# A change to a kernel

A Trainium2 kernel in Tile for eight cores. Each change is traced through the code before it is run; then its result is given, and at the end why.

## The inputs

From the reference program:

~~~python
D_MODEL = 1024
BATCH = 1
SEQ = 256
DEPTH = 1
CHUNK = 64
N_LEFT_CHUNKS = 8
BAND = (N_LEFT_CHUNKS + 1) * CHUNK
ATT_HEADS = 8
HEAD_DIM = 64
ATT_WIDTH = ATT_HEADS * HEAD_DIM
MAX_REL = 128
SGU_BLOCK = 128
SGU_GROUPS = 8
SGU_WIDTH = 512
SGU_GROUP_DIM = SGU_WIDTH // SGU_GROUPS
IN_WIDTH = 3 * ATT_WIDTH + 2 * SGU_WIDTH
N_BRANCHES = 2
N_EXPERTS = 32
TOP_K = 4
D_EXPERT = D_MODEL
SWIGLU_LIMIT = 7.0
SWIGLU_ALPHA = 1.702
EXPERT_BLOCK = 256
N_MOD = 6
EPS = 1e-6
kernel_name = "hybrid_chunk_attn_gmlp_moe_block"
_drawn_inputs = setup_float32
def setup_float32(seed: int = 0) -> dict:
    key = jax.random.key(0)
    ks = jax.random.split(key, 26)
    L, D = DEPTH, D_MODEL
    def nrm(k, shape, scale):
        return jax.random.normal(k, shape, jnp.float32) * scale
    return {
        "x": nrm(ks[0], (BATCH, SEQ, D), 1.0),
        "c": nrm(ks[1], (BATCH, D), 1.0),
        "w_ada": nrm(ks[2], (L, D, N_MOD * D), D ** -0.5),
        "b_ada": nrm(ks[3], (L, N_MOD * D), 0.02),
        "g_pre_mix": 1.0 + nrm(ks[4], (L, D), 0.05),
        "g_post_mix": 1.0 + nrm(ks[5], (L, D), 0.05),
        "w_in": nrm(ks[6], (L, D, IN_WIDTH), D ** -0.5),
        "rel_bias": nrm(ks[7], (L, ATT_HEADS, 2 * MAX_REL + 1), 0.5),
        "sgu_ln_g": 1.0 + nrm(ks[8], (L, SGU_WIDTH), 0.05),
        "sgu_ln_b": nrm(ks[9], (L, SGU_WIDTH), 0.02),
        "w_spatial": nrm(ks[10], (L, SGU_GROUPS, SGU_BLOCK, SGU_BLOCK), 0.5 * SGU_BLOCK ** -0.5),
        "b_spatial": 1.0 + nrm(ks[11], (L, SGU_GROUPS, SGU_BLOCK), 0.1),
        "w_branch_a": nrm(ks[12], (L, ATT_WIDTH, D), ATT_WIDTH ** -0.5),
        "w_branch_b": nrm(ks[13], (L, SGU_WIDTH, D), SGU_WIDTH ** -0.5),
        "w_gate": nrm(ks[14], (L, D, N_BRANCHES * D), D ** -0.5),
        "b_gate": nrm(ks[15], (L, N_BRANCHES * D), 0.02),
        "w_out": nrm(ks[16], (L, D, D), D ** -0.5),
        "g_pre_ffn": 1.0 + nrm(ks[17], (L, D), 0.05),
        "g_post_ffn": 1.0 + nrm(ks[18], (L, D), 0.05),
        "w_router": nrm(ks[19], (L, D, N_EXPERTS), D ** -0.5),
        "b_router": nrm(ks[20], (L, N_EXPERTS), 0.01),
        "w_gate_up": nrm(ks[21], (L, N_EXPERTS, D, 2 * D_EXPERT), D ** -0.5),
        "b_gate_up": nrm(ks[22], (L, N_EXPERTS, 2 * D_EXPERT), 0.02),
        "w_down": nrm(ks[23], (L, N_EXPERTS, D_EXPERT, D), D_EXPERT ** -0.5),
        "b_down": nrm(ks[24], (L, N_EXPERTS, D), 0.02),
    }
def setup_float32(seed=0):
    import zlib
    import numpy as np
    out = dict(_drawn_inputs(seed))
    spreads = {}
    factors = {'b_gate': 4.127, 'b_gate_up': 6.096, 'b_down': 8.0, 'sgu_ln_g': 3.2, 'sgu_ln_b': 3.494}
    for name, (base, spread) in spreads.items():
        noise = np.random.default_rng([zlib.crc32(name.encode()), seed]).standard_normal(out[name].shape)
        drawn = base * np.exp(spread * noise) if base else spread * noise
        out[name] = __import__('jax').numpy.asarray(drawn.astype(out[name].dtype))
    for name, factor in factors.items():
        out[name] = (out[name] * factor).astype(out[name].dtype)
    return out
def setup_inputs():
    return {k: jnp.asarray(v).astype(jnp.bfloat16) for k, v in setup_float32(0).items()}
~~~

## The kernel

This version passes the check below. Parts that the changes do not touch are left out, as marked.

~~~python
import concourse.bass as bass
import concourse.dve_ops as dve_ops
import concourse.tile as tile
from concourse import mybir
BF = mybir.dt.bfloat16
F16 = mybir.dt.float16
F32 = mybir.dt.float32
I32 = mybir.dt.int32
AF = mybir.ActivationFunctionType
ALU = mybir.AluOpType
AX = mybir.AxisListType
PE = mybir.EngineType.PE
# ... lines 13 to 19 left out
NE = 4
WBUFS = 27
R2 = 0.7071067811865476
ALPHA = 1.702
def input_shard_spec():
    return {
        "w_ada": (None, None, ALL8),
        "b_ada": (None, ALL8),
        "w_in": (None, ALL8, None),
        "rel_bias": (None, ALL8, None),
        "sgu_ln_g": (None, ALL8),
        "sgu_ln_b": (None, ALL8),
        "w_spatial": (None, ALL8, None, None),
        "b_spatial": (None, ALL8, None),
        "w_branch_a": (None, None, ALL8),
        "w_branch_b": (None, None, ALL8),
        "w_out": (None, ALL8, None),
        "w_gate_up": (None, ALL8, None, None),
        "b_gate_up": (None, ALL8, None),
        "w_down": (None, ALL8, None, None),
        "b_down": (None, ALL8, None),
    }
def kernel(tc: tile.TileContext, ins: dict, outs: list) -> None:
    nc = tc.nc
    out = outs[0]
    with (
        tc.sbuf_pool(name="const", bufs=1) as cp,
        tc.sbuf_pool(name="wts", bufs=WBUFS) as wp,
        tc.manual_schedule(engines={PE, DVE, ACT, POOL, SP}),
    ):
        _body(tc, nc, ins, out, cp, wp)
def _body(tc, nc, ins, out, cp, wp):
    work = tc.sbuf_pool(name="work", bufs=1, reuse_waits="tile")
    sp = work.__enter__()
    mm = nc.tensor.matmul
    act = nc.scalar.activation
    ts = nc.vector.tensor_scalar
    tt = nc.vector.tensor_tensor
    stt = nc.vector.scalar_tensor_tensor
    modall = cp.tile([128, 8, 6], F32, name="modall")
    w_in = cp.tile([128, 8, 5, 64], BF, name="w_in")
    statall = cp.tile([128, 8, 4], F32, name="statall")
    yall = cp.tile([128, 8, 256], F16, name="yall")
    recv1 = [cp.tile([128, 2, 512], F16, name=f"recv1_{i}") for i in range(2)]
    h2all = cp.tile([128, 2, 1024], F16, name="h2all")
    mr = cp.tile([128, 2, NE], BF, name="mr")
# ... lines 66 to 139 stand in the diff
            units.append(("g", e, fc))
            units.append(("l", e, fc))
        for dc in range(4):
            units.append(("d", e, dc))
    wtile = {}
    def load_unit(i):
        kind, e, c = units[i]
        t = wp.tile([128, 8, 256], BF, name="wu")
        if kind == "d":
            src = ins["w_down"][0, e, :, c * 256 : (c + 1) * 256]
        else:
            o = 1024 if kind == "l" else 0
            src = ins["w_gate_up"][0, e, :, o + c * 256 : o + (c + 1) * 256]
        src = src.rearrange("(k p) c -> p k c", p=128)
        for j in range(4):
            nc.sync.dma_start(out=t[:, 2 * j : 2 * j + 2, :], in_=src[:, 2 * j : 2 * j + 2, :])
        wtile[units[i]] = t
    loaded = [0]
    def load_next():
# ... lines 159 to 166 stand in the diff
    flip = cp.tile([128, 128], BF, name="flip")
    nc.gpsimd.memset(flip[:], 0.0)
    nc.gpsimd.affine_select(out=flip[:], in_=flip[:], compare_op=ALU.not_equal, fill=1.0, base=-127, pattern=[[1, 128]], channel_multiplier=1)
    umask = cp.tile([128, 128], BF, name="umask")
    nc.gpsimd.memset(umask[:], 1.0)
    nc.gpsimd.affine_select(out=umask[:], in_=umask[:], compare_op=ALU.is_gt, fill=0.0, base=0, pattern=[[1, 128]], channel_multiplier=-1)
    iota = cp.tile([128, 256], BF, name="iota")
    nc.gpsimd.iota(iota[:], pattern=[[1, 256]], base=0, channel_multiplier=0, allow_small_or_imprecise_dtypes=True)
    mhalf = cp.tile([128, 2], F32, name="mhalf")
    nc.vector.memset(mhalf[:], -0.5)
    onesb = cp.tile([128, 128], BF, name="onesb")
    nc.vector.memset(onesb[:], 1.0)
    mrow = cp.tile([1, 2, 128], BF, name="mrow")
# ... lines 180 to 182 left out
    idb = cp.tile([128, 128], BF, name="idb")
    nc.vector.tensor_copy(idb[:], idf[:])
    idh = cp.tile([128, 128], F16, name="idh")
    nc.vector.tensor_copy(idh[:], idf[:])
    gsum = cp.tile([128, 4, 32], F32, name="gsum")
    selh = cp.tile([128, 2, 2, 16], F16, name="selh")
    selv = sp.tile([32, 4, 2, 4, 32], F16, name="selv")
    tmp32 = sp.tile([128, 32], F32, name="tmp32")
    tmp16 = sp.tile([128, 16], F32, name="tmp16")
    def constants():
        nc.vector.tensor_reduce(out=tmp32[:], in_=idf[:].rearrange("p (q t) -> p t q", q=4), axis=AX.X, op=ALU.add)
        ts(gsum[:], tmp32[:].unsqueeze(1).to_broadcast([128, 4, 32]), 1.0 / 1024, None, ALU.mult)
        nc.vector.tensor_reduce(out=tmp16[:], in_=idf[:].rearrange("p (r t) -> p t r", r=8), axis=AX.X, op=ALU.add)
# ... lines 196 to 198 left out
        for hc in range(2):
            src = idh[0:32, 0:32].rearrange("m (v q h) -> m h v q", v=4, q=4)[:, hc]
            nc.vector.tensor_copy(selv[:, :, hc], src.unsqueeze(3).to_broadcast([32, 4, 4, 32]))
    with tc.collective(
        replica_groups=RG,
        shared_outs=[modall[:], w_in[:], statall[:], yall[:], h2all[:], mr[:], gr[:], outall[:]] + [r[:] for r in recv1] + [r[:] for r in recv2],
        sems=13,
    ) as cc:
        s_mod, s_win, s_stat, s_y, s_r1, s_h2, s_m, s_g, s_out = cc.sems[0:9]
        s_r2 = cc.sems[9:13]
# ... lines 209 to 214 stand in the diff
            stt(sqj[:, 1, :], x[:, 1, :], 1.0, x[:, 1, :], ALU.mult, ALU.mult, accum_out=ssx[:, 1:2])
# ... lines 216 to 235 stand in the diff
            def mod_mm(j2):
                for j in (2 * j2, 2 * j2 + 1):
                    for k in range(8):
                        mm(pm[:, j, :], lhsT=w_ada[j2][:, k, (j % 2) * 128 : (j % 2) * 128 + 128], rhs=cact[:, k, :], start=k == 0, stop=k == 7)
            def x_tr(h):
                for k in range(8):
                    nc.tensor.transpose(xt[k // 4][:, k % 4, h * 128 : (h + 1) * 128], xs[:, h, k * 128 : (k + 1) * 128], idh[:])
# ... lines 243 to 248 left out
            tt(modc[:], pm[:, :, 0], vc[:, 8:14], ALU.add)
            tt(modc[:], modc[:], pm[:, :, 1], ALU.add)
            inc = cc.remote_dma_broadcast_einops(modall[:], modc[:], remote_sem=s_mod, repeat="R p f -> S p R f")
            cc.wait_inc(s_mod, inc, acquire=[modall[:]])
            wsend = sp.tile([128, 8, 5, 64], BF, name="wsend")
            nc.vector.tensor_copy(wsend[:, :, 0:3, :], wrow[:, 0:3].rearrange("p j s c -> p s j c"))
# ... lines 255 to 273 stand in the diff
            hT = sp.tile([128, 8, 256], F16, name="hT")
            for k in range(8):
                src = xt[k // 4][:, k % 4, :]
                if k % 2 == 0:
# ... lines 278 to 292 stand in the diff
                    mm(pvz[h][:], lhsT=hT[:, k, h * 128 : (h + 1) * 128], rhs=w_in[:, k, 2:5:2, :], start=k == 0, stop=k == 7)
            ev = sp.tile([128, 2, 64], F32, name="ev")
            gv = sp.tile([128, 2, 64], F32, name="gv")
            stat = sp.tile([128, 4], F32, name="stat")
            sqv = sp.tile([128, 64], F32, name="sqv")
            v_sb = sp.tile([128, 2, 64], F16, name="v_sb")
            for h in range(2):
                act(ev[:, h, :], pvz[h][:, 1, :], AF.Erf, scale=R2)
                stt(gv[:, h, :], ev[:, h, :], 1.0, pvz[h][:, 1, :], ALU.add, ALU.mult, accum_out=stat[:, h : h + 1])
            for h in range(2):
                act(sqv[:], gv[:, h, :], AF.Square, accum_out=stat[:, 2 + h : 3 + h])
            inc = cc.remote_dma_broadcast_einops(statall[:], stat[:], remote_sem=s_stat, repeat="R p f -> S p R f")
            cc.wait_inc(s_stat, inc, acquire=[statall[:]])
            pqk = ps([128, 256])
            for k in range(8):
                mm(pqk[:], lhsT=w_in[:, k, 0:2, :], rhs=hT[:, k, :], start=k == 0, stop=k == 7)
            qT = sp.tile([64, 256], F16, name="qT")
# ... lines 310 to 320 stand in the diff
                o = sc[:, off : off + 128]
                mm(o, lhsT=hk[:, hi, :], rhs=flip[:], start=True, stop=False)
# ... lines 323 to 328 stand in the diff
            pn = sp.tile([128, 384], F16, name="pn")
            spans = ((0, 128), (128, 384))
# ... lines 331 to 352 stand in the diff
            ts(mu[:], ssum[:], 1.0 / 512, None, ALU.mult)
            var = sp.tile([128, 2], F32, name="var")
            tt(var[:], mu[:, 0:2], mu[:, 0:2], ALU.mult)
# ... lines 356 to 398 stand in the diff
            pba = ps([128, 256])
            pbb = ps([128, 256])
            for r in range(8):
                mm(pba[:], lhsT=w_br[0:64, r, :], rhs=yall[0:64, r, :], start=r == 0, stop=r == 7)
                mm(pbb[:], lhsT=w_br[64:128, r, :], rhs=yall[64:128, r, :], start=r == 0, stop=r == 7)
            ma = sp.tile([128, 256], F32, name="ma")
            mb = sp.tile([128, 256], F32, name="mb")
            tt(ma[:], gate[:, 0, :], pba[:], ALU.mult)
            tt(mb[:], gate[:, 1, :], pbb[:], ALU.mult)
            mg = sp.tile([128, 2, 8, 16], F16, name="mg")
            tok = "p (s h t) -> p s h t"
            tt(mg[:].rearrange("p h s t -> p s h t"), ma[:].rearrange(tok, s=8, h=2), mb[:].rearrange(tok, s=8, h=2), ALU.add)
            yp = [sp.tile([128, 2, 512], F16, name=f"yp{n}") for n in range(2)]
            inc = 0
            for n in range(2):
                for h in range(2):
                    py = ps([128, 512])
                    mm(py[:], lhsT=mg[:, h, :, :], rhs=w_o[:, n * 512 : (n + 1) * 512], start=True, stop=True)
                    if h == 0:
                        nc.vector.tensor_copy(yp[n][:, h, :], py[:])
                    else:
                        act(yp[n][:, h, :], py[:], AF.Identity)
                inc += cc.remote_dma_broadcast_einops(recv1[n][:], yp[n][:], remote_sem=s_r1, rearrange="R (S t) h c -> S (R t) h c")
            cc.wait_inc(s_r1, inc, acquire=[r[:] for r in recv1])
            tp2 = ps([128, 64], BF)
            nc.tensor.transpose(tp2[:], v2[:], idb[0:64, 0:64])
# ... lines 425 to 430 stand in the diff
                    mm(pyo[q * 32 : (q + 1) * 32, :], lhsT=selh[:, h, :, :], rhs=recv1[q // 2][:, h, (q % 2) * 256 : (q % 2) * 256 + 256],
                       start=h == 0, stop=h == 1, tile_position=(0, q * 32))
            t1 = sp.tile([128, 256], F32, name="t1")
            act(jk[0][:], pyo[:], AF.Square, accum_out=st4[:, 0:1])
            tt(t1[:], pyo[:], gg1[:], ALU.mult)
            stt(jk[1][:], t1[:], 2.0, xo[:], ALU.mult, ALU.mult, accum_out=st4[:, 1:2])
            act(jk[0][:], t1[:], AF.Square, accum_out=st4[:, 2:3])
            pst = ps([128, 4])
            mm(pst[:], lhsT=gsum[:].rearrange("p a b -> p (a b)"), rhs=st4[:], start=True, stop=True)
# ... lines 440 to 442 left out
            ts(r1[:], pst[:, 0:1], EPS, None, ALU.add)
            nc.gpsimd.tensor_tensor(r1[:], r1[:], mhalf[:, 0:1], ALU.pow)
            nc.vector.tensor_copy(s4[:], pst[:])
            stt(r2[:], s4[:, 2:3], r1[:], s4[:, 1:2], ALU.mult, ALU.add)
            stt(r2[:], r2[:], r1[:], s4[:, 3:4], ALU.mult, ALU.add)
            ts(r2[:], r2[:], 0.0, EPS, ALU.max, ALU.add)
            nc.gpsimd.tensor_tensor(r2[:], r2[:], mhalf[:, 0:1], ALU.pow)
            x1 = cp.tile([128, 256], F32, name="x1")
            stt(x1[:], t1[:], r1[:], xo[:], ALU.mult, ALU.add)
            h2f = sp.tile([128, 256], F32, name="h2f")
            stt(h2f[:], x1[:], r2[:], aa2[:], ALU.mult, ALU.mult)
            tt(h2f[:], h2f[:], bb2[:], ALU.add)
            h2h = sp.tile([128, 2, 256], F16, name="h2h")
            nc.vector.tensor_copy(h2h[:, 0, :], h2f[:])
            tt(h2h[:, 1, :], h2f[:], h2h[:, 0, :], ALU.subtract)
            p2 = [ps([32, 2, 256]) for _ in range(2)]
            for q in range(4):
                mm(p2[q // 2][:, q % 2, :], lhsT=idh[:, q * 32 : (q + 1) * 32], rhs=h2h[:, 0, :], start=True, stop=True)
# ... lines 461 to 472 stand in the diff
            cc.wait_inc(s_h2, inc, acquire=[h2all[:]])
# ... lines 474 to 480 stand in the diff
            msk = sp.tile([32, 32], BF, name="msk")
            ts(msk[:], pl[:], m8[:, 3:4], None, ALU.is_ge)
            inc = 0
            for h in range(2):
                inc += cc.remote_dma_broadcast_einops(mr[:, h, :], msk[h * 16 : (h + 1) * 16, :], remote_sem=s_m, rearrange="R t (S e) -> S (R t) e")
            cc.wait_inc(s_m, inc, acquire=[mr[:]])
            dl = sp.tile([32, 32], F32, name="dl")
            ts(dl[:], pl[:], m8[:, 0:1], None, ALU.subtract)
            sa = sp.tile([32, 32], F32, name="sa")
            sb = sp.tile([32, 32], F32, name="sb")
            act(sa[:], dl[:], AF.Sigmoid)
            act(sb[:], dl[:], AF.Sigmoid, scale=-1.0)
            nc.vector.reciprocal(sb[:], sb[:])
            tt(sa[:], sa[:], sb[:], ALU.mult)
            gs = sp.tile([32, 1], F32, name="gs")
            G = sp.tile([32, 32], F32, name="G")
            stt(G[:], msk[:], 1.0, sa[:], ALU.mult, ALU.mult, accum_out=gs[:])
            nc.vector.reciprocal(gs[:], gs[:])
            ts(G[:], G[:], gs[:], None, ALU.mult)
# ... lines 500 to 503 left out
            mkf = cp.tile([128, 2, NE], F32, name="mkf")
            nc.vector.tensor_copy(mkf[:], mr[:])
            pd = ps([128, 3, NE])
            mm(pd[:, 2, :], lhsT=onesb[:], rhs=mr[:, 0, :], start=True, stop=False)
            mm(pd[:, 2, :], lhsT=onesb[:], rhs=mr[:, 1, :], start=False, stop=True)
            mm(pd[:, 0, :], lhsT=umask[:], rhs=mr[:, 0, :], start=True, stop=True)
            mm(pd[:, 1, :], lhsT=umask[:], rhs=mr[:, 1, :], start=True, stop=False)
            mm(pd[:, 1, :], lhsT=onesb[:], rhs=mr[:, 0, :], start=False, stop=True)
            cnt = cp.tile([128, NE], I32, name="cnt")
            ts(cnt[:], pd[:, 2, :], 1.0, None, ALU.max)
            pos = cp.tile([128, 2, NE], F32, name="pos")
# ... lines 515 to 518 left out
            oh = mp.tile([128, NE, 2, 256], BF, name="oh")
            ohg = mp.tile([128, NE, 2, 256], BF, name="ohg")
            ohT = mp.tile([128, NE, 2, 256], BF, name="ohT")
# ... lines 522 to 526 left out
        yp2 = [mp.tile([128, 2, 256], F16, name=f"yp2_{q}") for q in range(4)]
        ysum = mp.tile([128, 2, 1024], F16, name="ysum")
        grb = mp.tile([128, 2, NE], BF, name="grb")
        grT = mp.tile([NE, 2, 128], BF, name="grT")
# ... lines 531 to 534 left out
        def registers(e):
            n = nc.values_load(cnt[0:1, e : e + 1], engines=(PE, DVE, ACT), min_val=1, max_val=256,
                               skip_runtime_bounds_check_because="a count of 256 tokens, clamped to at least 1")
            n1 = ((n - 1) >> 7) * 255 + 1
            for en in (nc.tensor, nc.vector, nc.scalar):
                a, b, c = (en.shape_register(3 * e + i) for i in range(3))
                en.move_shape([a, b, c], [[(1, n)], [(1, n), (256, 2)], [(1, n1)]])
                for i, r in enumerate((a, b, c)):
                    sr[i, e, en.engine] = r
        def dy(i, ap, e, en):
            return ap.shape_from_register(sr[i, e, en])
        def onehots(e):
            for h in range(2):
                ts(oh[:, e, h, :], iota[:], pos[:, h, e : e + 1], mkf[:, h, e : e + 1], ALU.is_equal, ALU.mult)
        def gated(e):
            for h in range(2):
                nc.gpsimd.tensor_scalar(ohg[:, e, h, :], iota[:], pos[:, h, e : e + 1], gr[:, h, e : e + 1], ALU.is_equal, ALU.mult)
        def gather(e):
            X = xg[e % 2]
            for kb in range(4):
                pg = pq.tile([128, 2, 256], F32, name="pq")
                for k2 in range(2):
                    k = kb * 2 + k2
                    for h in range(2):
                        mm(dy(0, pg[:, k2, :], e, PE), lhsT=h2all[:, h, k * 128 : (k + 1) * 128], rhs=dy(0, oh[:, e, h, :], e, PE), start=h == 0, stop=h == 1)
                if kb % 2 == 0:
                    nc.vector.tensor_copy(dy(1, X[:, kb * 2 : kb * 2 + 2, :], e, DVE), dy(1, pg[:], e, DVE))
                else:
                    act(dy(1, X[:, kb * 2 : kb * 2 + 2, :], e, ACT), dy(1, pg[:], e, ACT), AF.Identity)
        def product(e, fc):
            A, i = av[e % 2], fc % 2
            ts(dy(1, l1[i][:], e, DVE), dy(1, l1[i][:], e, DVE), 8.0 / ALPHA, -6.0 / ALPHA, ALU.min, ALU.max)
            for ft in range(2):
                nc.vector.custom_op(dve_ops.TENSOR_MUL_SAT, out=dy(0, A[:, fc * 2 + ft, :], e, DVE), in0=dy(0, g1[i][:, ft, :], e, DVE), in1=dy(0, l1[i][:, ft, :], e, DVE), s0=3e38, s1=-3e38)
        def gate_up(e):
            X = xg[e % 2]
            for fc in range(4):
                wg_, wl_ = wtile["g", e, fc], wtile["l", e, fc]
                i = fc % 2
                pg = pq.tile([128, 2, 256], F32, name="pq")
                pl_ = pq.tile([128, 2, 256], F32, name="pq")
                for ft in range(2):
                    f = fc * 2 + ft
                    for k in range(8):
                        mm(dy(0, pg[:, ft, :], e, PE), lhsT=wg_[:, k, ft * 128 : (ft + 1) * 128], rhs=dy(0, X[:, k, :], e, PE), start=k == 0, stop=k == 7)
                    ts(dy(0, g1[i][:, ft, :], e, DVE), dy(0, pg[:, ft, :], e, DVE), bgu[:, e, f : f + 1], 7.0, ALU.add, ALU.min)
                for ft in range(2):
                    f = fc * 2 + ft
                    for k in range(8):
                        mm(dy(0, pl_[:, ft, :], e, PE), lhsT=wl_[:, k, ft * 128 : (ft + 1) * 128], rhs=dy(0, X[:, k, :], e, PE), start=k == 0, stop=k == 7)
                    act(dy(0, l1[i][:, ft, :], e, ACT), dy(0, pl_[:, ft, :], e, ACT), AF.Identity, bias=bgu[:, e, 8 + f : 9 + f], scale=1.0 / ALPHA)
                    if ft == 0:
                        act(dy(1, g1[i][:], e, ACT), dy(1, g1[i][:], e, ACT), AF.Silu, scale=ALPHA)
                load_next()
                load_next()
# ... lines 590 to 592 left out
        def transposed(e):
            po = pq.tile([128, 2, 2, 128], BF, name="pq")
            for s in range(2):
                for h in range(2):
                    nc.tensor.transpose(po[:, s, h, :], ohg[:, e, h, s * 128 : (s + 1) * 128], idb[:])
            nc.vector.tensor_copy(ohT[:, e, :, :], po[:].rearrange("p s h t -> p s (h t)"))
        def acc(h, dc, last):
            if last:
                return pacc[h][dc % 2][:, 0:256]
            return pacc[h][dc // 2][:, (dc % 2) * 256 : (dc % 2) * 256 + 256]
# ... lines 603 to 609 stand in the diff
                    for h in range(2):
                        mm(acc(h, dc, last), lhsT=idh[:], rhs=ysum[:, h, c0:c1], start=True, stop=False)
                py = pq.tile([128, 2, 256], F32, name="pq")
                for f in range(8):
                    mm(py[:, 0, :], lhsT=A[:, f, 0:128], rhs=wd[:, f, :], start=f == 0, stop=f == 7)
                for f in range(8):
                    mm(dy(2, py[:, 1, :], e, PE), lhsT=A[:, f, 128:256], rhs=dy(2, wd[:, f, :], e, PE), start=f == 0, stop=f == 7)
# ... lines 617 to 626 stand in the diff
                        else:
                            act(yp2[dc][:, h, :], o, AF.Identity)
                if e == NE - 2 and dc % 2 == 1:
                    nc.vector.tensor_copy(ysum[:, 0, c0 - 256 : c1], pacc[0][dc // 2][:])
                    act(ysum[:, 1, c0 - 256 : c1], pacc[1][dc // 2][:], AF.Identity)
# ... lines 632 to 637 stand in the diff
            registers(0)
            gather(0)
            for e in range(NE):
                gated(e)
            for e in range(NE):
                if e + 1 < NE:
                    onehots(e + 1)
                gate_up(e)
                if e == 0:
                    nc.vector.tensor_copy(grb[:], gr[:])
                    pgt = pq.tile([NE, 2, 128], BF, name="pq")
                    for h in range(2):
                        nc.tensor.transpose(pgt[:, h, :], grb[:, h, :], idb[:])
                    nc.vector.tensor_copy(grT[:], pgt[:])
                    for h in range(2):
                        for d in range(2):
                            mm(pacc[h][d][:], lhsT=grT[:, h, :], rhs=bd[:, d * 512 : (d + 1) * 512], start=True, stop=False)
                transposed(e)
                if e + 1 < NE:
# ... lines 657 to 659 left out
        with tc.psum_pool(name="psl", bufs=1, reuse_waits="tile") as pz:
            pyo = pz.tile([128, 256], F32, name="pyo2")
            for q in range(4):
                for h in range(2):
                    mm(pyo[q * 32 : (q + 1) * 32, :], lhsT=selh[:, h, :, :], rhs=recv2[q][:, h, :], start=h == 0, stop=h == 1, tile_position=(0, q * 32))
# ... lines 665 to 667 left out
            pr = pz.tile([128, 1], F32, name="pr2")
            mm(pr[:], lhsT=gsum[:].rearrange("p a b -> p (a b)"), rhs=s[:], start=True, stop=True)
            r = mp.tile([128, 1], F32, name="fr")
            ts(r[:], pr[:], EPS, None, ALU.add)
            nc.gpsimd.tensor_tensor(r[:], r[:], mhalf[:, 0:1], ALU.pow)
            o = mp.tile([128, 256], F32, name="fo")
            stt(o[:], pyo[:], r[:], gg2[:], ALU.mult, ALU.mult)
            ob = mp.tile([128, 256], BF, name="fob")
            tt(ob[:], o[:], x1[:], ALU.add)
# ... lines 677 to 683 left out
~~~

## The check

Each version is built for the chip and then run in the instruction-level simulator with its race detector on. The run must end, and the outputs must be finite and agree with the reference within bounds. A version can fail by a data race, a semaphore race, a deadlock, NaN or inf, wrong values, a read of memory that it has not written, or a refusal by the build. The simulator fills memory that was never written with NaN and refuses most reads of bytes that still belong to an earlier tile. Tile gives a tile its slot at its first write; tiles of one tag take their slots in the order in which the code first writes them, while other ready work may be reordered; a deadlock over slots is found when the kernel is built. The race detector takes semaphore waits and drains, with what follows from them, as order. Queue order serves between TensorE's matmuls and transposes, except in the row-tile case below; on another engine it does not order a compute instruction's write after an earlier compute instruction's read, whatever the distance. It also counts as data races, when nothing orders them, two engines on one PSUM bank and 32-partition quadrant, reads included; two matmuls from different row tiles of one tiling mode into one bank and quadrant; and two Pool instructions in which different Q7 cores both read or both write the same 16 partitions, the cores being counted from each operand's start partition. A wait on an engine's compute instruction covers its earlier compute instructions. Most reads of SBUF or PSUM bytes last written under another tensor's name are refused, padding included.

## Change 1, to the kernel above

~~~diff
--- before.py
+++ after.py
@@ -66,74 +66,84 @@
     gr = cp.tile([128, 2, NE], F32, name="gr")
     recv2 = [cp.tile([128, 2, 256], F16, name=f"recv2_{q}") for q in range(4)]
     outall = cp.tile([128, 8, 256], BF, name="outall")
-    v1 = cp.tile([48, 128], BF, name="v1")
     vec = lambda n: ins[n].rearrange("o (k p) -> (o k) p", p=128)
+    v1 = sp.tile([22, 128], BF, name="v1")
+    vb = sp.tile([26, 128], BF, name="vb")
     x = sp.tile([128, 2, 1024], BF, name="x")
     xv = ins["x"].rearrange("o (h p) d -> p (o h) d", p=128)
     wav = ins["w_ada"].rearrange("o (k p) c -> p (o k) c", p=128)
     w_ada = [wp.tile([128, 8, 256], BF, name="wu") for _ in range(3)]
     relr = sp.tile([1, 384], BF, name="relr")
     rb = ins["rel_bias"]
-    def load_ada(j):
-        for k in (0, 4):
-            nc.sync.dma_start(out=w_ada[j][:, k : k + 4, :], in_=wav[:, k : k + 4, j * 256 : (j + 1) * 256])
+    wrow = sp.tile([128, 5, 8, 64], BF, name="wrow")
+    wsp = sp.tile([128, 128], BF, name="wsp")
+    bsp = sp.tile([1, 128], BF, name="bsp")
+    lnb = sp.tile([128, 64], BF, name="lnb")
+    lngc = sp.tile([128, 1], BF, name="lngc")
+    ext = nc.dram_tensor("relext", [1, 384], BF)
+    hk = sp.tile([128, 2, 128], BF, name="hk")
+    w_g = wp.tile([128, 8, 2, 128], BF, name="wu")
+    w_bo = wp.tile([128, 2, 1024], BF, name="wu")
+    w_br = w_bo[:, 0, :].rearrange("p (r c) -> p r c", r=8)
+    w_o = w_bo[:, 1, :]
+    xo = cp.tile([128, 256], BF, name="xo")
+    w_r = cp.tile([128, 4, 2, 32], BF, name="w_r")
+    b_r = cp.tile([1, 32], BF, name="b_r")
+    v2 = cp.tile([64, 128], BF, name="v2")
+    bd = cp.tile([NE, 1024], BF, name="bd")
+    def hankel(base_ap):
+        return bass.AP(base_ap.tensor, base_ap.offset, [[1, 128], [1, 128]])
+    def ld(out_, in_):
+        nc.sync.dma_start(out=out_, in_=in_)
+    def load_ada(j, k):
+        ld(w_ada[j][:, k : k + 4, :], wav[:, k : k + 4, j * 256 : (j + 1) * 256])
     nc.scalar.dma_start(out=v1[0:8, :], in_=vec("c"))
-    nc.sync.dma_start(out=x[:, 0, :], in_=xv[:, 0, :])
-    nc.sync.dma_start(out=x[:, 1, :], in_=xv[:, 1, :])
-    load_ada(0)
+    nc.scalar.dma_start(out=relr[:, 0:128], in_=rb[0, :, 129:257])
     nc.scalar.dma_start(out=v1[8:14, :], in_=vec("b_ada"))
     nc.scalar.dma_start(out=v1[14:22, :], in_=vec("g_pre_mix"))
-    nc.scalar.dma_start(out=v1[24:32, :], in_=vec("g_post_mix"))
-    nc.scalar.dma_start(out=v1[32:40, :], in_=vec("g_pre_ffn"))
-    nc.scalar.dma_start(out=v1[40:48, :], in_=vec("g_post_ffn"))
+    ld(x[:, 0, :], xv[:, 0, :])
+    ld(x[:, 1, :], xv[:, 1, :])
+    load_ada(0, 0)
+    load_ada(0, 4)
+    load_ada(1, 0)
+    load_ada(1, 4)
     pid = nc.sync.partition_id()
     bgv = ins["b_gate"].rearrange("o (h s p) -> (o h) s p", h=2, s=8)
-    nc.sync.dma_start(out=v1[22:24, :], in_=bgv[:, bass.ds(pid, 1), :].rearrange("h s p -> (h s) p"))
-    load_ada(1)
-    load_ada(2)
-    nc.sync.dma_start(out=relr[:, 0:128], in_=rb[0, :, 129:257])
-    wrow = sp.tile([128, 5, 8, 64], BF, name="wrow")
-    for a, b in ((0, 3), (3, 5)):
-        nc.sync.dma_start(out=wrow[:, a:b].rearrange("p j s c -> p (j s c)"), in_=ins["w_in"][0, :, a * 512 : b * 512])
-    wsp = sp.tile([128, 128], BF, name="wsp")
-    nc.sync.dma_start(out=wsp[:], in_=ins["w_spatial"].rearrange("o g t s -> (o g t) s"))
-    bsp = sp.tile([1, 128], BF, name="bsp")
-    nc.sync.dma_start(out=bsp[:], in_=ins["b_spatial"].rearrange("o g t -> (o g) t"))
-    lnb = sp.tile([128, 64], BF, name="lnb")
-    nc.sync.dma_start(out=lnb[:], in_=ins["sgu_ln_b"][:, :].to_broadcast([128, 64]))
-    lngc = sp.tile([128, 1], BF, name="lngc")
-    nc.sync.dma_start(out=lngc[64:128, :], in_=ins["sgu_ln_g"].rearrange("o (c u) -> (o c) u", u=1))
-    ext = nc.dram_tensor("relext", [1, 384], BF)
-    hk = sp.tile([128, 2, 128], BF, name="hk")
-    def hankel(base_ap):
-        return bass.AP(base_ap.tensor, base_ap.offset, [[1, 128], [1, 128]])
-    nc.sync.dma_start(out=hk[:, 0, :], in_=hankel(rb[0, :, 1:129]))
-    w_g = wp.tile([128, 8, 2, 128], BF, name="wu")
     wgv = ins["w_gate"].rearrange("o (k p) (h s c) -> p (o k) h s c", p=128, h=2, s=8)
-    nc.vector.memset(relr[:, 128:384], 0.0)
-    nc.vector.tensor_scalar(relr[:, 128:384], relr[:, 128:384], 1.0, relr[:, 127:128], ALU.mult, ALU.add)
-    nc.sync.dma_start(out=ext[:, :], in_=relr[:])
+    xov = ins["x"].rearrange("o (s t) (q c) -> (o s) q t c", s=8, q=4)
+    load_ada(2, 0)
+    load_ada(2, 4)
+    ld(vb[0:2, :], bgv[:, bass.ds(pid, 1), :].rearrange("h s p -> (h s) p"))
+    ld(wrow[:, 0:3].rearrange("p j s c -> p (j s c)"), ins["w_in"][0, :, 0:1536])
+    ld(wsp[:], ins["w_spatial"].rearrange("o g t s -> (o g t) s"))
+    ld(wrow[:, 3:5].rearrange("p j s c -> p (j s c)"), ins["w_in"][0, :, 1536:2560])
+    ld(hk[:, 0, :], hankel(rb[0, :, 1:129]))
+    ld(ext[:, :], relr[:])
     for h in range(2):
-        nc.sync.dma_start(out=w_g[:, :, h, :], in_=wgv[:, :, h, bass.ds(pid, 1), :].rearrange("p k s c -> p k (s c)"))
-    w_bo = wp.tile([128, 2, 1024], BF, name="wu")
-    w_br = w_bo[:, 0, :].rearrange("p (r c) -> p r c", r=8)
-    nc.sync.dma_start(out=hk[:, 1, :], in_=hankel(ext[0:1, 0:128]))
-    nc.sync.dma_start(out=w_br[0:64], in_=ins["w_branch_a"].rearrange("o (h d) c -> d (o h) c", d=64))
-    nc.sync.dma_start(out=w_br[64:128], in_=ins["w_branch_b"].rearrange("o (h d) c -> d (o h) c", d=64))
-    w_o = w_bo[:, 1, :]
-    nc.sync.dma_start(out=w_o, in_=ins["w_out"].rearrange("o k c -> (o k) c"))
-    xo = cp.tile([128, 256], BF, name="xo")
-    xov = ins["x"].rearrange("o (s t) (q c) -> (o s) q t c", s=8, q=4)
-    for q in range(4):
-        nc.sync.dma_start(out=xo[q * 32 : (q + 1) * 32, :], in_=xov[bass.ds(pid, 1), q, :, :].rearrange("o t c -> (o t) c"))
-    w_r = cp.tile([128, 8, 32], BF, name="w_r")
-    nc.sync.dma_start(out=w_r[:], in_=ins["w_router"].rearrange("o (k p) e -> p (o k) e", p=128))
-    b_r = cp.tile([1, 32], BF, name="b_r")
-    nc.sync.dma_start(out=b_r[:], in_=ins["b_router"][:, :])
-    v2 = cp.tile([64, 128], BF, name="v2")
-    nc.sync.dma_start(out=v2[:], in_=ins["b_gate_up"].rearrange("o e (m p) -> (o e m) p", p=128))
-    bd = cp.tile([NE, 1024], BF, name="bd")
-    nc.sync.dma_start(out=bd[:], in_=ins["b_down"].rearrange("o e d -> (o e) d"))
+        for k in (0, 4):
+            ld(w_g[:, k : k + 4, h, :], wgv[:, k : k + 4, h, bass.ds(pid, 1), :].rearrange("p k s c -> p k (s c)"))
+            if h == 0 and k == 0:
+                ld(hk[:, 1, :], hankel(ext[0:1, 0:128]))
+                ld(lnb[:], ins["sgu_ln_b"][:, :].to_broadcast([128, 64]))
+            elif h == 0:
+                ld(bsp[:], ins["b_spatial"].rearrange("o g t -> (o g) t"))
+                ld(lngc[64:128, :], ins["sgu_ln_g"].rearrange("o (c u) -> (o c) u", u=1))
+            elif k == 0:
+                ld(vb[2:10, :], vec("g_post_mix"))
+            else:
+                ld(vb[10:18, :], vec("g_pre_ffn"))
+    ld(w_br[0:64], ins["w_branch_a"].rearrange("o (h d) c -> d (o h) c", d=64))
+    ld(vb[18:26, :], vec("g_post_ffn"))
+    ld(w_br[64:128], ins["w_branch_b"].rearrange("o (h d) c -> d (o h) c", d=64))
+    ld(w_o, ins["w_out"].rearrange("o k c -> (o k) c"))
+    late = [
+        lambda: [ld(xo[q * 32 : (q + 1) * 32, :], xov[bass.ds(pid, 1), q, :, :].rearrange("o t c -> (o t) c")) for q in range(2)],
+        lambda: [ld(xo[q * 32 : (q + 1) * 32, :], xov[bass.ds(pid, 1), q, :, :].rearrange("o t c -> (o t) c")) for q in range(2, 4)],
+        lambda: ld(w_r[:], ins["w_router"].rearrange("o (q p h) e -> p (o q) h e", q=4, h=2)),
+        lambda: ld(b_r[:], ins["b_router"][:, :]),
+        lambda: ld(v2[:], ins["b_gate_up"].rearrange("o e (m p) -> (o e m) p", p=128)),
+        lambda: ld(bd[:], ins["b_down"].rearrange("o e d -> (o e) d")),
+    ]
     units = []
     for e in range(NE):
         for fc in range(4):
@@ -159,8 +169,10 @@
         if loaded[0] < len(units):
             load_unit(loaded[0])
             loaded[0] += 1
-    for _ in range(WBUFS - 5):
+    for i in range(WBUFS - 5):
         load_next()
+        if i < len(late):
+            late[i]()
     idf = cp.tile([128, 128], F32, name="idf")
     nc.gpsimd.memset(idf[:], 0.0)
     nc.gpsimd.affine_select(out=idf[:], in_=idf[:], compare_op=ALU.not_equal, fill=1.0, base=0, pattern=[[-1, 128]], channel_multiplier=1)
@@ -209,6 +221,12 @@
         with tc.psum_pool(name="psf", bufs=8) as pp:
             def ps(shape, dt=F32):
                 return pp.tile(shape, dt, name="pf")
+            tp = ps([128, 22], BF)
+            nc.tensor.transpose(tp[:], v1[:], idb[0:22, 0:22])
+            vc = cp.tile([128, 22], F32, name="vc")
+            sc_ = sp.tile([128, 8], F32, name="sc_")
+            cf = sp.tile([128, 8], F32, name="cf")
+            cact = sp.tile([128, 8, 2], F16, name="cact")
             ssx = sp.tile([128, 2], F32, name="ssx")
             sqj = sp.tile([128, 2, 1024], BF, name="sqj")
             act(sqj[:, 0, :], x[:, 0, :], AF.Square, accum_out=ssx[:, 0:1])
@@ -216,20 +234,15 @@
             rx = sp.tile([128, 2], F32, name="rx")
             ts(rx[:], ssx[:], 1.0 / 1024, EPS, ALU.mult, ALU.add)
             nc.gpsimd.tensor_tensor(rx[:], rx[:], mhalf[:], ALU.pow)
-            tp = ps([128, 48], BF)
-            nc.tensor.transpose(tp[:], v1[:], idb[0:48, 0:48])
-            vc = cp.tile([128, 48], F32, name="vc")
             nc.vector.tensor_copy(vc[:], tp[:])
-            sc_ = sp.tile([128, 8], F32, name="sc_")
             act(sc_[:], vc[:, 0:8], AF.Sigmoid)
-            cf = sp.tile([128, 8], F32, name="cf")
-            tt(cf[:], sc_[:], vc[:, 0:8], ALU.mult)
-            cact = sp.tile([128, 8, 2], F16, name="cact")
-            nc.vector.tensor_copy(cact[:, :, 0], cf[:])
-            tt(cact[:, :, 1], cf[:], cact[:, :, 0], ALU.subtract)
             xs = sp.tile([128, 2, 1024], F16, name="xs")
             ts(xs[:, 0, :], x[:, 0, :], rx[:, 0:1], None, ALU.mult)
             act(xs[:, 1, :], x[:, 1, :], AF.Identity, scale=rx[:, 1:2])
+            tt(cf[:], sc_[:], vc[:, 0:8], ALU.mult)
+            nc.vector.tensor_copy(cact[:, :, 0], cf[:])
+            tt(cact[:, :, 1], cf[:], cact[:, :, 0], ALU.subtract)
+            ts(relr[:, 128:384], onesb[0:1, :].unsqueeze(1).to_broadcast([1, 2, 128]), relr[:, 127:128], None, ALU.mult)
             constants()
             xt = [ps([128, 4, 256], F16) for _ in range(2)]
             pm = ps([128, 6, 2])
@@ -255,19 +268,6 @@
             nc.vector.tensor_copy(wsend[:, :, 3:5, :], wrow[:, 3:5].rearrange("p j s c -> p s j c"))
             inc = cc.remote_dma_broadcast_einops(w_in[:].rearrange("p r j c -> p r (j c)"), wsend[:].rearrange("p s j c -> p s (j c)"), remote_sem=s_win, rearrange="R p S f -> S p R f")
             cc.wait_inc(s_win, inc, acquire=[w_in[:]])
-            wm = sp.tile([128, 128], BF, name="wm")
-            nc.gpsimd.affine_select(out=wm[:], in_=wsp[:], compare_op=ALU.is_ge, fill=0.0, base=0, pattern=[[-1, 128]], channel_multiplier=1)
-            pw = ps([128, 128], BF)
-            nc.tensor.transpose(pw[:], wm[:], idb[:])
-            wmT = sp.tile([128, 128], F16, name="wmT")
-            nc.vector.tensor_copy(wmT[:], pw[:])
-            pq_ = ps([128, 128])
-            mm(pq_[64:128, :], lhsT=lnb[:], rhs=wmT[:], start=True, stop=False)
-            mm(pq_[64:128, :], lhsT=onesb[0:1, 0:64], rhs=bsp[:], start=False, stop=True)
-            Q = sp.tile([128, 128], F32, name="Q")
-            ts(Q[64:128, :], pq_[64:128, :], 0.5, None, ALU.mult)
-            lngh = sp.tile([128, 1], F32, name="lngh")
-            ts(lngh[64:128, :], lngc[64:128, :], 0.5, None, ALU.mult)
             mod = modall[:].rearrange("p r f -> p (r f)")
             mA = sp.tile([128, 8], F32, name="mA")
             stt(mA[:], mod[:, 8:16], 1.0, vc[:, 14:22], ALU.add, ALU.mult)
@@ -278,15 +278,6 @@
                     ts(hT[:, k, :], src, mA[:, k : k + 1], mod[:, k : k + 1], ALU.mult, ALU.add)
                 else:
                     act(hT[:, k, :], src, AF.Identity, bias=mod[:, k : k + 1], scale=mA[:, k : k + 1])
-            bco = cp.tile([128, 4, 8], F32, name="bco")
-            tt(bco[:, 0, :], mod[:, 16:24], vc[:, 24:32], ALU.mult)
-            stt(bco[:, 1, :], mod[:, 32:40], 1.0, vc[:, 32:40], ALU.add, ALU.mult)
-            nc.vector.tensor_copy(bco[:, 2, :], mod[:, 24:32])
-            tt(bco[:, 3, :], mod[:, 40:48], vc[:, 40:48], ALU.mult)
-            bcw = sp.tile([128, 2, 32], F16, name="bcw")
-            bcv = bco[:].rearrange("p a b -> p (a b)")
-            nc.vector.tensor_copy(bcw[:, 0, :], bcv)
-            tt(bcw[:, 1, :], bcv, bcw[:, 0, :], ALU.subtract)
             pvz = [ps([128, 2, 64]) for _ in range(2)]
             for h in range(2):
                 for k in range(8):
@@ -310,11 +301,10 @@
             kT = sp.tile([64, 256], F16, name="kT")
             ts(qT[:], pqk[0:64, :], 0.125, None, ALU.mult)
             act(kT[:], pqk[64:128, :], AF.Identity)
-            pu = ps([128, 256])
-            for k in range(8):
-                mm(pu[64:128, :], lhsT=w_in[:, k, 3, :], rhs=hT[:, k, :], start=k == 0, stop=k == 7)
-            eu = sp.tile([128, 256], F32, name="eu")
-            act(eu[64:128, :], pu[64:128, :], AF.Erf, scale=R2)
+            for h in range(2):
+                act(v_sb[:, h, :], pvz[h][:, 0, :], AF.Identity)
+            wm = sp.tile([128, 128], BF, name="wm")
+            nc.gpsimd.affine_select(out=wm[:], in_=wsp[:], compare_op=ALU.is_ge, fill=0.0, base=0, pattern=[[-1, 128]], channel_multiplier=1)
             sc = ps([128, 384])
             blocks = ((0, 0, 0, 0, True), (128, 1, 0, 1, False), (256, 1, 1, 0, True))
             for off, qt, kt, hi, diag in blocks:
@@ -323,6 +313,17 @@
                 if diag:
                     mm(o, lhsT=mrow[:, 0, :], rhs=mrow[:, 1, :], start=False, stop=False)
                 mm(o, lhsT=qT[:, qt * 128 : (qt + 1) * 128], rhs=kT[:, kt * 128 : (kt + 1) * 128], start=False, stop=True)
+            pw = ps([128, 128], BF)
+            nc.tensor.transpose(pw[:], wm[:], idb[:])
+            wmT = sp.tile([128, 128], F16, name="wmT")
+            nc.vector.tensor_copy(wmT[:], pw[:])
+            pu = ps([128, 256])
+            for k in range(8):
+                mm(pu[64:128, :], lhsT=w_in[:, k, 3, :], rhs=hT[:, k, :], start=k == 0, stop=k == 7)
+            pq_ = ps([128, 128])
+            mm(pq_[64:128, :], lhsT=lnb[:], rhs=wmT[:], start=True, stop=False)
+            mm(pq_[64:128, :], lhsT=onesb[0:1, 0:64], rhs=bsp[:], start=False, stop=True)
+            eu = sp.tile([128, 256], F32, name="eu")
             nmx = sp.tile([128, 2], F32, name="nmx")
             sme = sp.tile([128, 2], F32, name="sme")
             pe_ = sp.tile([128, 384], F32, name="pe_")
@@ -331,22 +332,7 @@
             for i, (a, b) in enumerate(spans):
                 nc.vector.tensor_reduce(out=nmx[:, i : i + 1], in_=sc[:, a:b], axis=AX.X, op=ALU.max, negate=True)
                 act(pe_[:, a:b], sc[:, a:b], AF.Exp, bias=nmx[:, i : i + 1], accum_out=sme[:, i : i + 1])
-            gu = sp.tile([128, 256], F32, name="gu")
-            stt(gu[64:128, :], eu[64:128, :], 1.0, pu[64:128, :], ALU.add, ALU.mult)
-            for i, (a, b) in enumerate(spans):
-                nc.vector.reciprocal(sme[:, i : i + 1], sme[:, i : i + 1])
-                ts(pn[:, a:b], pe_[:, a:b], sme[:, i : i + 1], None, ALU.mult)
-            gate = sp.tile([128, 2, 256], F32, name="gate")
-            pgs = []
-            for i in range(2):
-                pg = ps([128, 256])
-                for k in range(8):
-                    mm(pg[:], lhsT=w_g[:, k, i, :], rhs=hT[:, k, :], start=k == 0, stop=k == 7)
-                pgs.append(pg)
-            pt = ps([128, 3, 128], F16)
-            for i in range(3):
-                nc.tensor.transpose(pt[:, i, :], pn[:, i * 128 : (i + 1) * 128], idh[:])
-            v_copy = [nc.scalar.activation(v_sb[:, h, :], pvz[h][:, 0, :], AF.Identity) for h in range(2)]
+            act(eu[64:128, :], pu[64:128, :], AF.Erf, scale=R2)
             ssum = sp.tile([128, 4], F32, name="ssum")
             nc.vector.tensor_reduce(out=ssum[:], in_=statall[:].rearrange("p r s -> p s r"), axis=AX.X, op=ALU.add)
             mu = sp.tile([128, 4], F32, name="mu")
@@ -356,43 +342,57 @@
             stt(var[:], mu[:, 2:4], 4 * EPS, var[:], ALU.add, ALU.subtract)
             rstd = sp.tile([128, 2], F32, name="rstd")
             nc.gpsimd.tensor_tensor(rstd[:], var[:], mhalf[:], ALU.pow)
+            Q = sp.tile([128, 128], F32, name="Q")
+            lngh = sp.tile([128, 1], F32, name="lngh")
+            for i, (a, b) in enumerate(spans):
+                nc.vector.reciprocal(sme[:, i : i + 1], sme[:, i : i + 1])
+                ts(pn[:, a:b], pe_[:, a:b], sme[:, i : i + 1], None, ALU.mult)
+            vnh = sp.tile([128, 2, 64], F16, name="vnh")
+            for h in range(2):
+                ts(vnh[:, h, :], gv[:, h, :], mu[:, h : h + 1], rstd[:, h : h + 1], ALU.subtract, ALU.mult)
+            ts(Q[64:128, :], pq_[64:128, :], 0.5, None, ALU.mult)
+            ts(lngh[64:128, :], lngc[64:128, :], 0.5, None, ALU.mult)
+            gu = sp.tile([128, 256], F32, name="gu")
+            pt = ps([128, 3, 128], F16)
+            for i in range(3):
+                nc.tensor.transpose(pt[:, i, :], pn[:, i * 128 : (i + 1) * 128], idh[:])
             pts = sp.tile([128, 3, 128], F16, name="pts")
-            nc.vector.tensor_copy(pts[:], pt[:])
-            vnh = sp.tile([128, 2, 64], F16, name="vnh")
-            for h in range(2):
-                ts(vnh[:, h, :], gv[:, h, :], mu[:, h : h + 1], rstd[:, h : h + 1], ALU.subtract, ALU.mult)
+            act(pts[:], pt[:], AF.Identity)
+            stt(gu[64:128, :], eu[64:128, :], 1.0, pu[64:128, :], ALU.add, ALU.mult)
+            psg = ps([128, 256])
+            for h in range(2):
+                mm(psg[64:128, h * 128 : (h + 1) * 128], lhsT=vnh[:, h, :], rhs=wmT[:], start=True, stop=True)
             yT = sp.tile([128, 256], F16, name="yT")
             pya = ps([64, 256])
             mm(pya[:, 0:128], lhsT=v_sb[:, 0, :], rhs=pts[:, 0, :], start=True, stop=True)
             mm(pya[:, 128:256], lhsT=v_sb[:, 0, :], rhs=pts[:, 1, :], start=True, stop=False)
             mm(pya[:, 128:256], lhsT=v_sb[:, 1, :], rhs=pts[:, 2, :], start=False, stop=True)
-            act(yT[0:64, :], pya[:], AF.Identity)
-            psg = ps([128, 256])
-            for h in range(2):
-                mm(psg[64:128, h * 128 : (h + 1) * 128], lhsT=vnh[:, h, :], rhs=wmT[:], start=True, stop=True)
             sg = sp.tile([128, 2, 128], F32, name="sg")
             stt(sg[64:128, :, :], psg[64:128, :].rearrange("p (h t) -> p h t", h=2), lngh[64:128, :],
                 Q[64:128, :].unsqueeze(1).to_broadcast([64, 2, 128]), ALU.mult, ALU.add)
             tt(yT[64:128, :], sg[64:128, :, :].rearrange("p h t -> p (h t)"), gu[64:128, :], ALU.mult)
+            act(yT[0:64, :], pya[:], AF.Identity)
             inc = cc.remote_dma_broadcast_einops(yall[:], yT[:], remote_sem=s_y, repeat="R p f -> S p R f")
             cc.wait_inc(s_y, inc, acquire=[yall[:]])
+            tpb = ps([128, 26], BF)
+            nc.tensor.transpose(tpb[:], vb[:], idb[0:26, 0:26])
+            vcb = cp.tile([128, 26], F32, name="vcb")
+            nc.vector.tensor_copy(vcb[:], tpb[:])
+            bco = cp.tile([128, 4, 8], F32, name="bco")
+            tt(bco[:, 0, :], mod[:, 16:24], vcb[:, 2:10], ALU.mult)
+            stt(bco[:, 1, :], mod[:, 32:40], 1.0, vcb[:, 10:18], ALU.add, ALU.mult)
+            nc.vector.tensor_copy(bco[:, 2, :], mod[:, 24:32])
+            tt(bco[:, 3, :], mod[:, 40:48], vcb[:, 18:26], ALU.mult)
+            bcw = sp.tile([128, 2, 32], F16, name="bcw")
+            bcv = bco[:].rearrange("p a b -> p (a b)")
+            nc.vector.tensor_copy(bcw[:, 0, :], bcv)
+            tt(bcw[:, 1, :], bcv, bcw[:, 0, :], ALU.subtract)
+            gate = sp.tile([128, 2, 256], F32, name="gate")
             for i in range(2):
-                act(gate[:, i, :], pgs[i][:], AF.Sigmoid, bias=vc[:, 22 + i : 23 + i])
-            prt = ps([32, 2, 128], F16)
-            for i in range(2):
-                nc.tensor.transpose(prt[:, i, :], bcw[:, i, :], idh[:])
-            brw = sp.tile([32, 2, 128], F16, name="brw")
-            nc.vector.tensor_copy(brw[:], prt[:])
-            rows = []
-            for v in range(4):
-                pr = ps([128, 2, 128])
-                for hc in range(2):
-                    for i in range(2):
-                        mm(pr[:, hc, :], lhsT=selv[:, v, hc, :, :], rhs=brw[:, i, :], start=i == 0, stop=i == 1)
-                rt = cp.tile([128, 256], F32, name=f"row{v}")
-                act(rt[:], pr[:].rearrange("p a b -> p (a b)"), AF.Identity)
-                rows.append(rt)
-            gg1, aa2, bb2, gg2 = rows
+                pg = ps([128, 256])
+                for k in range(8):
+                    mm(pg[:], lhsT=w_g[:, k, i, :], rhs=hT[:, k, :], start=k == 0, stop=k == 7)
+                act(gate[:, i, :], pg[:], AF.Sigmoid, bias=vcb[:, i : i + 1])
             st4 = sp.tile([128, 4], F32, name="st4")
             jk = [sp.tile([128, 256], BF, name=f"jk{i}") for i in range(2)]
             act(jk[0][:], xo[:], AF.Square, accum_out=st4[:, 3:4])
@@ -425,6 +425,21 @@
             bgu = cp.tile([128, NE, 16], F32, name="bgu")
             nc.vector.tensor_copy(bgu[:], tp2[:].rearrange("p (e m) -> p e m", e=NE))
             ts(bgu[:, :, 8:16], bgu[:, :, 8:16], 1.0, 1.0 / ALPHA, ALU.add, ALU.mult)
+            prt = ps([32, 2, 128], F16)
+            for i in range(2):
+                nc.tensor.transpose(prt[:, i, :], bcw[:, i, :], idh[:])
+            brw = sp.tile([32, 2, 128], F16, name="brw")
+            nc.vector.tensor_copy(brw[:], prt[:])
+            rows = []
+            for v in range(4):
+                pr = ps([128, 2, 128])
+                for hc in range(2):
+                    for i in range(2):
+                        mm(pr[:, hc, :], lhsT=selv[:, v, hc, :, :], rhs=brw[:, i, :], start=i == 0, stop=i == 1)
+                rt = cp.tile([128, 256], F32, name=f"row{v}")
+                act(rt[:], pr[:].rearrange("p a b -> p (a b)"), AF.Identity)
+                rows.append(rt)
+            gg1, aa2, bb2, gg2 = rows
             pyo = ps([128, 256])
             for q in range(4):
                 for h in range(2):
@@ -461,12 +476,12 @@
             ph = ps([128, 2, 2, 128], F16)
             for i in range(2):
                 for hc in range(2):
-                    nc.tensor.transpose(ph[:, i, hc, :], h2h[:, i, hc * 128 : (hc + 1) * 128], idh[:])
+                    nc.tensor.transpose(ph[:, i, hc, :], h2h[:, i, hc::2], idh[:])
             h2s = sp.tile([32, 4, 256], F16, name="h2s")
             act(h2s[:, 0:2, :], p2[0][:], AF.Identity)
             h2T = sp.tile([128, 2, 2, 128], F16, name="h2T")
             nc.vector.tensor_copy(h2T[:], ph[:])
-            nc.vector.tensor_copy(h2s[:, 2:4, :], p2[1][:])
+            act(h2s[:, 2:4, :], p2[1][:], AF.Identity)
             inc = 0
             for h in range(2):
                 inc += cc.remote_dma_broadcast_einops(h2all[:, h, :], h2s[h * 16 : (h + 1) * 16, :, :].rearrange("t q c -> t (q c)"), remote_sem=s_h2, repeat="R t c -> S (R t) c")
@@ -474,7 +489,7 @@
             pl = ps([32, 32])
             for k in range(8):
                 for i in range(2):
-                    mm(pl[:], lhsT=h2T[:, i, k % 2, (k // 2) * 32 : (k // 2) * 32 + 32], rhs=w_r[:, k, :], start=k == 0 and i == 0, stop=False)
+                    mm(pl[:], lhsT=h2T[:, i, k % 2, (k // 2) * 32 : (k // 2) * 32 + 32], rhs=w_r[:, k // 2, k % 2, :], start=k == 0 and i == 0, stop=False)
             mm(pl[:], lhsT=onesb[0:1, 0:32], rhs=b_r[:], start=False, stop=True)
             m8 = sp.tile([32, 8], F32, name="m8")
             nc.vector.max(m8[:], pl[:])
@@ -603,7 +618,7 @@
         def down(e):
             A, y = av[e % 2], yk[e % 2]
             last = e == NE - 1
-            for dc in range(4):
+            def product_d(dc):
                 wd = wtile["d", e, dc]
                 c0, c1 = dc * 256, (dc + 1) * 256
                 if last:
@@ -617,10 +632,12 @@
                 load_next()
                 nc.vector.tensor_copy(y[:, 0, c0:c1], py[:, 0, :])
                 act(dy(2, y[:, 1, c0:c1], e, ACT), dy(2, py[:, 1, :], e, ACT), AF.Identity)
+            def combine(dc):
+                c0, c1 = dc * 256, (dc + 1) * 256
                 for h in range(2):
                     o = acc(h, dc, last)
-                    mm(dy(2, o, e, PE), lhsT=ohT[:, e, 1, h * 128 : (h + 1) * 128], rhs=dy(2, y[:, 1, c0:c1], e, PE), start=False, stop=False)
-                    mm(o, lhsT=ohT[:, e, 0, h * 128 : (h + 1) * 128], rhs=y[:, 0, c0:c1], start=False, stop=last or (e == NE - 2 and dc % 2 == 1))
+                    mm(o, lhsT=ohT[:, e, 0, h * 128 : (h + 1) * 128], rhs=y[:, 0, c0:c1], start=False, stop=False)
+                    mm(dy(2, o, e, PE), lhsT=ohT[:, e, 1, h * 128 : (h + 1) * 128], rhs=dy(2, y[:, 1, c0:c1], e, PE), start=False, stop=last or (e == NE - 2 and dc % 2 == 1))
                     if last:
                         if h == 0:
                             nc.vector.tensor_copy(yp2[dc][:, h, :], o)
@@ -632,6 +649,14 @@
                 if last:
                     inc = cc.remote_dma_broadcast_einops(recv2[dc][:], yp2[dc][:], remote_sem=s_r2[dc], rearrange="R (S t) h c -> S (R t) h c")
                     cc.wait_inc(s_r2[dc], inc, acquire=[recv2[dc][:]])
+            for dc in range(4):
+                product_d(dc)
+                if last:
+                    combine(dc)
+                elif dc > 0:
+                    combine(dc - 1)
+            if not last:
+                combine(3)
         with tc.psum_pool(name="psacc", bufs=1, reuse_waits="tile") as pa_, tc.psum_pool(name="pse", bufs=4, reuse_waits="tile") as pq:
             pacc = [[pa_.tile([128, 512], F32, name=f"pacc{h}{d}") for d in range(2)] for h in range(2)]
             onehots(0)
~~~

### Trace

1. Hunks in order.
 - Hunk 1: `v1` shrinks to 22 rows and moves to pool `sp`. `vb` (26 rows) is new. All loads go through `ld` in a new order, the memset and tensor_scalar on `relr[:, 128:384]` go, and `late` is new.
 - Hunk 2: the unit loop interleaves `late[i]()`.
 - Hunks 3 and 4: `tp` and `vc` have 22 columns and come earlier. `relr[:, 128:384]` is now written in the psf section.
 - Hunks 5 to 9: `wm`, `pw`, `pu`, `pq_`, `Q`, the `v_sb` copies, `gate` and `bco` move. `tpb` and `vcb` are new.
 - Hunk 10: the row broadcast (`prt`, `pr`) moves behind `tp2`.
 - Hunks 11 and 12: the router contraction uses an even/odd split.
 - Hunks 13 and 14: `down` is split into `product_d` and `combine`.

2. `v1` and `vb` rows. `v1` gets 0:8 from `c`, 8:14 from `b_ada` (6144/8 = 768 = 6 rows) and 14:22 from `g_pre_mix`, all 22 before `nc.tensor.transpose(tp[:], v1[:], idb[0:22, 0:22])`. `vb` gets 0:2, 2:10, 10:18 and 18:26, all 26. The PSUM page makes a 2-byte transpose write pairs of slots; 22 and 26 are even, so each element keeps its own address. `vc` is read at 0:8, 8:14 and 14:22, `vcb` at 0:1, 1:2, 2:10, 10:18 and 18:26. These indices agree.

3. Who writes `relr` before its first full read? The printed order is:
 - `relr = sp.tile([1, 384], BF, name="relr")`;
 - `nc.scalar.dma_start(out=relr[:, 0:128], in_=rb[0, :, 129:257])`, writing elements 0..127;
 - `ld(ext[:, :], relr[:])`, reading elements 0..383;
 - much later, inside the psf section, `ts(relr[:, 128:384], onesb[0:1, :]..., relr[:, 127:128], None, ALU.mult)`, writing 128..383.
 The removed pair `nc.vector.memset(relr[:, 128:384], 0.0)` and its tensor_scalar stood before the store to `ext`. Nothing in their place stands there now.

4. Could the store be deferred as the `late` entries are? `ld` is a plain function calling `nc.sync.dma_start(out=out_, in_=in_)` at once. `late` holds only `xo`, `w_r`, `b_r`, `v2` and `bd`. So the store is traced before the `ts`. Dependencies come from the access history at trace time: the store waits for the ACT-queue DMA on 0..127, and the later `ts` waits for the store as a write after a read. Nothing in this kernel makes the earlier-traced reader wait for the later-traced writer. The hunk's lines from `relr` to the store are all printed, so no omitted line can fill the gap. The order is the wrong way round on every schedule.

5. Following the bytes. The store carries 256 bf16 elements that no instruction has written, filled with NaN in the simulator. `ld(hk[:, 1, :], hankel(ext[0:1, 0:128]))` reads `ext[p + c]` with p and c in 0..127, so indices 0..254. Partition 0 gets 0..127, all good; partition 1 takes element 128 at c = 127; partition 64 has 64 bad columns; partition 127 has 127. `mm(o, lhsT=hk[:, hi, :], rhs=flip[:], ...)` uses hi = 1 for the block at offset 128, so NaN would reach `sc[:, 128:256]` and its softmax. The unwritten read itself comes first, at the store to `ext`.

6. The new `ts` as an instruction: output `[1, 256]`, input `[1, 2, 128]`, 256 elements each. Scalar `relr[:, 127:128]` is a bf16 pointer scalar, which the VectorE page permits. Whether the builder accepts the differing ranks is not shown by any printed line; the Trainium skill does not say. This stays an uncertainty and no finding.

7. Slots of `pf`, eight of them. First writes begin with `tp`, `pm` and the two `xt`, then `pvz0`, `pvz1`, `pqk`, `sc`, `pw`, `pu`, `pq_`, `pt`, `psg`, `pya`, `tpb`, `pg`, `pg`. The ninth, `pw`, needs `tp`, freed by the `vc` copy. `pu` and `pq_` need `pm`, read into `modc`, and `xt[0]`, read out by the `hT` loop. `pt` needs `xt[1]`, read out by that loop too. The last readers of `pvz`, the `v_sb` activations, now stand before `sc`. `pqk` is read by `qT` and `kT`, ahead of `psg`, `pya` and `tpb`. `sc` is read by Exp, ahead of the first `pg`. Every release precedes its taker in the code, so no slot cycle appears.

8. Tag `wu`: 3 + `w_g` + `w_bo` + 22 = 27 tiles at the start, as many as `WBUFS`. `product_d` keeps one `load_next()` per dc, so the order is unchanged. Growth in `sp` and `cp` together is about 256 bytes per partition.

9. Router. `w_r[p, q, h]` holds row q·256 + 2p + h. `h2h[:, i, hc::2]` transposes column 2p + hc of partition (q, t). For k = 5: hc = 1, q = 2, columns 64..95, weights `w_r[:, 2, 1, :]`. Both sides name row 513 + 2p, so the contraction is consistent.

10. `down`. For e = 0, `product_d(0)`, `product_d(1)`, `combine(0)`, and so on to `combine(3)`. For e = 2, `combine(1)` stops banks `pacc[h][0]` and copies to `ysum`; `combine(3)` does the same for `pacc[h][1]`. For e = 3, dc = 0 starts in `pacc[h][0]` after those copies and combines at once. Both y halves are written in `product_d` before `combine` reads them. The partial matmul only adds onto columns the full one has already written, so its new last place does no harm.

11. Weighing. The one certain fault is step 4: `ld(ext[:, :], relr[:])` precedes the only writer of `relr[:, 128:384]`. It lies in the opening loads, ahead of any arithmetic. The forecast is a read of never-written memory. A NaN report from the same bytes is the nearest alternative label, and a build refusal over step 6's shapes a smaller one.

Verdict before the run: it reads memory that it has not written, or goes out of bounds (chance of passing: 4 in 100).

### Result

The version read memory that it had not written, or went out of bounds.

~~~text
concourse.bass_interp.WorkerFailure: Worker process crashed during simulation: 1 (exit code 1), 2 (exit code 1), 3 (exit code 1), 4 (exit code 1), 5 (exit code 1), 6 (exit code 1), 7 (exit code 1), 8 (exit code 1)
Worker 1 raised RuntimeError: Attempt to read data for sbuf tensor relr_125 (id: 26) accessed memory that's partially uninitialized
(The other workers' errors are in this exception's `raised`, and on stderr.)
~~~

## Trying a fix

Steps 3 to 5 found this fault: `relr_125` in the message is the tile `relr`, and the partly uninitialized read is the store to `ext` of all 384 elements, traced before 128..383 are written. A repair must fill them before that store, leaving the loads in their new order.

~~~diff
--- before.py
+++ after.py
@@ -119,4 +119,6 @@
     ld(wrow[:, 3:5].rearrange("p j s c -> p (j s c)"), ins["w_in"][0, :, 1536:2560])
     ld(hk[:, 0, :], hankel(rb[0, :, 1:129]))
+    nc.vector.memset(relr[:, 128:384], 0.0)
+    nc.vector.tensor_scalar(relr[:, 128:384], relr[:, 128:384], 1.0, relr[:, 127:128], ALU.mult, ALU.add)
     ld(ext[:, :], relr[:])
     for h in range(2):
@@ -243,5 +245,4 @@
             nc.vector.tensor_copy(cact[:, :, 0], cf[:])
             tt(cact[:, :, 1], cf[:], cact[:, :, 0], ALU.subtract)
-            ts(relr[:, 128:384], onesb[0:1, :].unsqueeze(1).to_broadcast([1, 2, 128]), relr[:, 127:128], None, ALU.mult)
             constants()
             xt = [ps([128, 4, 256], F16) for _ in range(2)]
~~~

The memset and the add now write 128..383 ahead of the store, which waits for them and for the ACT-queue load of 0..127. Both instructions are those of the passing version, need no later tile and add no space. The late `ts`, whose shapes were uncertain, goes. What remains is a fault that the early stop hid, such as in the partial matmul that now closes each group in `combine`. It does not look wrong from the code. Chance of passing: 83 in 100.

The patched version passed the check.

The run confirms that the partly unwritten read is gone and that no second fault hid behind it in the simulator; the patched version was not run on a chip. The patch cures the fault, since both Vector instructions really write 128..383 before the store. It gives up the late single `ts`, so the Vector queue meets the wait for the load of 0..127 early. The store and the `hk[:, 1, :]` load could instead have moved behind that `ts`.

## Why change 1 failed

The rule against reading unwritten bytes comes from the check and the message. Before the change, a memset and a tensor_scalar ahead of the store protected these lines.

A chip's result would be at risk too (not run): the code carries whatever those bytes hold through `ext` and `hk[:, 1, :]` into `sc[:, 128:256]`, in place of the bias element `relr[:, 127:128]`.

The trace in hindsight. The forecast before the change's run was right. Steps 3 and 4 decided it.

Step 1 is false in its numbering. The diff has 16 hunks. The moves given to "Hunks 5 to 9" run on into hunk 10, where `Q`, `gate` and `bco` land and where `tpb` and `vcb` first appear. "Hunk 10: the row broadcast" arrives behind `tp2` in hunk 11; "Hunks 11 and 12: the router" are 12 and 13; "Hunks 13 and 14: `down`" are 14, 15 and 16. Its "All loads go through `ld`" is false too: the three loads of `v1` and the load of `relr[:, 0:128]` are issued with `nc.scalar.dma_start`, as step 3 quotes for `relr`, and `load_unit` still calls `nc.sync.dma_start` itself.

Recounted and sound: 256 unwritten elements, `ext` indices 0 to 254, 127 bad columns in partition 127, 27 `wu` tiles.

Step 7 rests partly on left-out lines, where `mod_mm` and `x_tr` are likely called. The patched version ended its run with those slots unchanged.

Step 6's doubt about ranks is settled for the build: the failing version holds that `ts` and reached simulation. The patched version drops it.

To carry over. When a change moves the instruction that fills part of a tile, find every read that touches that part, reads of the whole tile included, and check that the fill still stands before it in traced order, since Tile orders a read only after writes already traced.
